# A change to a kernel

A Trainium2 kernel in raw Bass. Each change is traced through the code before it is run; then its result is given, and at the end why.

## The inputs

From the reference program:

~~~python
D_MODEL = 1024
BATCH = 1
SEQ = 512
DEPTH = 1
CHUNK = 64
HEAD_DIM = 64
N_HEADS_A = 8
N_HEADS_B = 8
WIDTH_A = N_HEADS_A * HEAD_DIM
WIDTH_B = N_HEADS_B * HEAD_DIM
Q_BLOCK = 128
LEFT_CHUNKS = 8
BAND_CHUNKS = LEFT_CHUNKS + 1
BAND = BAND_CHUNKS * CHUNK
REL_CLIP = 128
N_REL = 2 * REL_CLIP + 1
D_FF = 2816
EPS = 1e-6
N_MOD = 9
FORGET_BIAS_CENTER = 3.0
NEG_INF = -1e30
IN_SIZES = (WIDTH_A, WIDTH_A, WIDTH_A, N_HEADS_A, WIDTH_B, WIDTH_B, WIDTH_B, D_MODEL, D_MODEL)
IN_COLS = sum(IN_SIZES)
kernel_name = "hybrid_fox_chunkrel_macaron_block"
_drawn_inputs = setup_inputs
def setup_inputs(seed: int = 0) -> dict:
    key = jax.random.key(seed)
    ks = jax.random.split(key, 24)
    nrm = lambda k, shape, s: jax.random.normal(k, shape, jnp.float32) * s
    L, D = DEPTH, D_MODEL
    return {
        "x": nrm(ks[0], (BATCH, SEQ, D), 1.0),
        "c": nrm(ks[1], (BATCH, D), 1.0),
        "ada_w": nrm(ks[2], (L, D, N_MOD * D), 0.5 * D ** -0.5),
        "ada_b": nrm(ks[3], (L, N_MOD * D), 0.02),
        "norm_ffn1": 1.0 + nrm(ks[4], (L, D), 0.05),
        "ffn1_w_gate": nrm(ks[5], (L, D, D_FF), D ** -0.5),
        "ffn1_w_up": nrm(ks[6], (L, D, D_FF), D ** -0.5),
        "ffn1_w_down": nrm(ks[7], (L, D_FF, D), D_FF ** -0.5),
        "norm_mix": 1.0 + nrm(ks[8], (L, D), 0.05),
        "mix_w_in": nrm(ks[9], (L, D, IN_COLS), D ** -0.5),
        "forget_b": FORGET_BIAS_CENTER + nrm(ks[10], (L, N_HEADS_A), 0.1),
        "branch_gate_b": nrm(ks[11], (L, 2 * D), 0.02),
        "rel_bias": nrm(ks[12], (L, N_HEADS_B, N_REL), 0.5),
        "branch_w_a": nrm(ks[13], (L, WIDTH_A, D), WIDTH_A ** -0.5),
        "branch_w_b": nrm(ks[14], (L, WIDTH_B, D), WIDTH_B ** -0.5),
        "mix_w_out": nrm(ks[15], (L, D, D), D ** -0.5),
        "norm_ffn2": 1.0 + nrm(ks[16], (L, D), 0.05),
        "ffn2_w_gate": nrm(ks[17], (L, D, D_FF), D ** -0.5),
        "ffn2_w_up": nrm(ks[18], (L, D, D_FF), D ** -0.5),
        "ffn2_w_down": nrm(ks[19], (L, D_FF, D), D_FF ** -0.5),
        "final_norm": 1.0 + nrm(ks[20], (D,), 0.05),
    }
def setup_inputs(seed=0):
    import zlib
    import numpy as np
    out = dict(_drawn_inputs(seed))
    spreads = {}
    factors = {'ada_b': 4.029,
     'norm_ffn1': 7.643,
     'norm_mix': 8.0,
     'forget_b': 64.0,
     'branch_gate_b': 50.826,
     'rel_bias': 5.314,
     'norm_ffn2': 7.763}
    for name, (base, spread) in spreads.items():
        noise = np.random.default_rng([zlib.crc32(name.encode()), seed]).standard_normal(out[name].shape)
        drawn = base * np.exp(spread * noise) if base else spread * noise
        out[name] = __import__('jax').numpy.asarray(drawn.astype(out[name].dtype))
    for name, factor in factors.items():
        out[name] = (out[name] * factor).astype(out[name].dtype)
    return out
~~~

## The kernel

This version passes the check below. Parts that the changes do not touch are left out, as marked.

~~~python
from contextlib import ExitStack
import concourse.bass as bass
from concourse import mybir
ALU = mybir.AluOpType
ACT = mybir.ActivationFunctionType
F32 = mybir.dt.float32
F32R = mybir.dt.float32r
BF16 = mybir.dt.bfloat16
ds = bass.ds
P = 128
EPS = 1e-6
NEG_INF = -1e30
BIG = 3.0e38
def hybrid_block(nc, x, c, ada_w, ada_b, norm_ffn1, ffn1_w_gate, ffn1_w_up, ffn1_w_down,
                 norm_mix, mix_w_in, forget_b, branch_gate_b, rel_bias, branch_w_a, branch_w_b,
                 mix_w_out, norm_ffn2, ffn2_w_gate, ffn2_w_up, ffn2_w_down, final_norm, out):
    _, SEQ, D = x.shape
    DT = D // P
    TT = SEQ // P
    FF = ffn1_w_gate.shape[2]
    FT = FF // P
# ... lines 22 to 29 left out
    UT = 8
    FREE = 2
    START = 1
    Y_START = START + 2
    assert SEQ == 512 and DT == 8 and FT == 22 and WA == WB == 512 and REL_CLIP == 128
    PARTS = [(0, 8), (8, 8), (16, 6)]
    U_GU1 = 0
    U_DN1 = U_GU1 + 2 * FT
    U_FA = U_DN1 + 3 * DT
# ... lines 39 to 44 left out
    U_DN2 = U_GU2 + 2 * FT
    U_END = U_DN2 + 3 * DT
# ... lines 47 to 49 left out
    OFF_G = 3 * WA + HA + 3 * WB
    QKV_OFF = (OFF_A, OFF_B)
    ORDER = (1, 0)
# ... lines 53 to 59 left out
    C_NF = C_GB + 2 * DT
# ... lines 61 to 64 left out
    ADA0, ADA1, ADA2 = 4, FT // 2 - 1, DT // 2
# ... lines 66 to 69 left out
    N_FIRST = 4
    DUMMIES = 44
# ... lines 72 to 78 stand in the diff
        def sb(name, shape, dt=F32, stack=None):
            if stack is None:
                return ctx.enter_context(nc.sbuf_tensor(name, shape, dt, side="right", align_bytes=128 if shape[-1] >= P else 32))
            return stack.enter_context(nc.sbuf_tensor(name, shape, dt, align_bytes=128 if shape[-1] >= P else 32))
        def sem(name):
            return ctx.enter_context(nc.semaphore(name))
        xT = sb("xT", [P, DT, SEQ])
        hH = sb("hH", [P, DT, SEQ], F32R)
        hL = sb("hL", [P, DT, SEQ], F32R)
# ... lines 88 to 90 left out
        ident = sb("ident", [P, P])
        ones = sb("ones", [P, P])
# ... lines 93 to 95 left out
        prm = sb("prm", [P, P])
# ... lines 97 to 104 left out
        nrm = sb("nrm", [P, 5, TT])
        tmp = sb("tmp", [P, 2, SEQ])
        work = sb("work", [P, 2 * SEQ])
        ssqa = work[:, 0:SEQ]
# ... lines 109 to 123 left out
            actH = sb("actH", [P, FT, SEQ], F32R, stack=in_ffn)
# ... lines 125 to 158 left out
        modrow = tmp[0:1, 0, :]
        modrows = prm_in[0:ADA1 * AC // P, :]
        xg = adaw[:, :, :, :].rearrange("p a b n -> p (a b) n")
        at_end = ExitStack()
        with at_end:
            y = sb("y", [P, TT, D], stack=at_end)
        bank = ctx.enter_context(nc.psum_tensor("bank", [P, 8, SEQ], F32))
        B_ADA, B_SSQ, B_FA = 4, 7, 2
        B_BC = (4, 6)
        B_DOWN = (6, 5)
        B_OUT = ((1, 2, 3), (5, 6, 5))
        B_V = 4
        B_IDLE = 3
        B_LAST = 3
# ... lines 173 to 179 stand in the diff
        rels_d = nc.dram_tensor("rels_d", [HB, 16, SEQ + 8], F32, kind="Internal").ap()
        relx_d = nc.dram_tensor("relx_d", [HB, SEQ + P], F32, kind="Internal").ap()
# ... lines 182 to 218 left out
        newton = sem("newton")
# ... lines 220 to 224 left out
        ssq_ps = sem("ssq_ps")
        silu_done = [[sem(f"silu{n}_{j}") for j in range(2)] for n in range(2)]
        prod_done = [[sem(f"prod{n}_{j}") for j in range(2)] for n in range(2)]
        actH_done = [sem(f"actH_done{n}") for n in range(2)]
        actL_done = [sem(f"actL_done{n}") for n in range(2)]
# ... lines 230 to 238 stand in the diff
        fa_act = sem("fa_act")
        negF_done = sem("negF_done")
# ... lines 241 to 273 left out
        xg_done = sem("xg_done")
        yt_done = [sem(f"yt_done{e}") for e in range(2)]
        y_ready = [sem(f"y_ready{e}") for e in range(2)]
        out_sent = sem("out_sent")
# ... lines 278 to 287 left out
        def pair_of(t, k):
            return t[:, k:k + 2, :].rearrange("p a b -> p (a b)")
        def regular(u):
# ... lines 291 to 296 stand in the diff
            return HOME[u] if u in HOME else regular(u)
        def tiles_of(w, cols, n=UT, k0=0):
            return w.rearrange("a (k p) n -> p (a k) n", p=P)[:, k0:k0 + n, cols]
        def sp_load(sp, base, stride, i, k, src):
            s = (base + k) % 2
# ... lines 302 to 325 left out
        def sp_pairs(sp, br):
            offs = QKV_OFF[ORDER[br]]
            with sp.Fori(0, PAIRS // 2) as i:
                for pp in range(2):
                    for k in range(5):
                        if k < 3:
                            cols = ds(i * 2 * P + offs[k] + pp * P, P)
                        else:
                            cols = ds(i * 4 * P + OFF_G + ORDER[br] * D + (2 * pp + k - 3) * P, P)
# ... lines 335 to 340 left out
        def load_first_block(eng, b):
            for q in range(2):
                for m in range(2):
                    cols = slice(m * D + b * (AC // 2), m * D + (b + 1) * (AC // 2))
# ... lines 345 to 349 left out
        def _(sp):
# ... lines 351 to 358 left out
            def load_first_unit(u):
                r, _, _, landed_in = first_slot(u)
                sp.dma_start(r[:, :].rearrange("p (k n) -> p k n", k=UT),
                             tiles_of((ffn1_w_gate, ffn1_w_up)[u % 2], slice(u // 2 * P, (u // 2 + 1) * P))).then_inc(landed_in, 16)
# ... lines 363 to 369 left out
            for k in range(2):
                sp.wait_ge(lo_done, k + 1 + FREE)
                sp.dma_start(raw[k][:, :].rearrange("p (k n) -> p k n", k=UT),
                             tiles_of((ffn1_w_gate, ffn1_w_up)[k], slice(2 * P, 3 * P))).then_inc(raw_in[k], 16)
# ... lines 374 to 379 left out
            with sp.Fori(0, DT // 2) as i:
                for k in range(2):
                    sp_load(sp, U_OUT, 2, i, k, tiles_of(mix_w_out, ds(i * 2 * P + k * P, P)))
# ... lines 383 to 388 stand in the diff
            sp.wait_ge(out_sent, 16 * 2 * TT)
        @block.gpsimd
        def _(pool):
            pool.wait_ge(consts_v, 3)
            nc.gpsimd.affine_select(out=ident[:, :], in_=ident[:, :], compare_op=ALU.not_equal, fill=1.0, base=0,
                                    pattern=[[-1, P]], channel_multiplier=1).then_inc(ident_made, 1)
            def first_rows(b):
                pool.wait_ge(adas_in[b][0], 32)
                nc.gpsimd.tensor_scalar(adasp[:, b, :], adas[:, b, 0, :], csilu[:, 0:1], None, ALU.mult).then_inc(adasp_step, 1)
                for k in range(1, ROWS_P):
                    scaled = sqx[:, 0:AC] if k % 2 else sqx[:, AC:]
                    pool.wait_ge(adasp_step, (b * ROWS_P + k) * 2 - 1 - b)
                    nc.gpsimd.tensor_scalar(scaled, adas[:, b, k, :], csilu[:, k:k + 1], None, ALU.mult).then_inc(adasp_step, 1)
# ... lines 402 to 426 left out
            def biases_a(i):
# ... lines 428 to 434 left out
                for t in T_ORDER:
                    own = biasA[:, :, T_OFF[t] + P * t:T_OFF[t] + P * (t + 1)]
                    nc.gpsimd.affine_select(out=own, in_=own, compare_op=ALU.is_ge, fill=NEG_INF, base=0,
# ... lines 438 to 444 stand in the diff
                    for b in range(ADA0):
# ... lines 446 to 459 left out
                if n == 2:
                    pool.wait_ge(unit_done, U_FA)
# ... lines 462 to 468 left out
                    pool.wait_ge(unit_done, U_FA + 3)
# ... lines 470 to 475 left out
        def _(act):
            def wait_apart(s, v):
                act.wait_ge(s, v)
            def prep(base, stride, i, k, n=UT):
                u = base + k
                if u >= U_END:
                    return
                s = u % 2
                act.wait_ge(raw_in[s], landed(base, stride, i, k))
                if u >= 2:
                    act.wait_ge(unit_done, u - 1 + i * stride)
                nc.scalar.activation(wH[s][:, :n * P], raw[s][:, :n * P], ACT.Copy).then_inc(hi_done, 1)
# ... lines 488 to 493 left out
            def prep_home(u, units):
                act.wait_ge(raw_in[u % 2], landed(u, 0, 0, 0))
                act.wait_ge(unit_done, units)
                nc.scalar.activation(home(u)[0], raw[u % 2][:, :], ACT.Copy).then_inc(hi_done, 1)
# ... lines 498 to 510 left out
            def half_square(m, d, e, nth):
                act.wait_ge(xh_done[m], nth)
                nc.scalar.activation(tmp[:, d % 2, HALF[e]], xT[:, d, HALF[e]], ACT.Square).then_inc(sqh_done[m], 1)
            def gate_up(n, u0, ada):
# ... lines 515 to 518 left out
                def hi(i, j):
                    wait_apart(prod_done[n][j], i + 1 + START)
                    nc.scalar.activation(actH[:, ds(i * 2 + j, 1), :], pr[:, j:j + 1, :], ACT.Copy).then_inc(actH_done[n], 1)
# ... lines 522 to 529 left out
                with act.Fori(1, FT // 2) as i:
                    for k in range(4):
                        if ada and k == 3:
                            act.wait_ge(ada_step, i * DT)
                            nc.scalar.activation(adacH[:, :], adac[:, :], ACT.Copy).then_inc(ada_hi, 1)
# ... lines 535 to 539 left out
            def squares(m, j, i):
                act.wait_ge(ssqa_done[m], i * 2 + j + START)
                wait_apart(x_done[m][j], i + 1 + START)
                nc.scalar.activation(tmp[:, j:j + 1, :], xT[:, ds(i * 2 + j, 1), :], ACT.Square).then_inc(sq_done[m], 1)
# ... lines 544 to 551 stand in the diff
                                t = ds(i * 2 + k // 3, 1)
                                nc.scalar.activation(xg[:, t, :], xT[:, t, :], ACT.Copy,
# ... lines 554 to 574 stand in the diff
                act.wait_ge(ada_step, DT * (ADA1 + ADA2))
                prep_home(U_FA + 2, 0)
                half_high(1, 0, range(2, 4))
                half_square(0, DT - 1, 1, 2)
                act.wait_ge(unit_done, U_FA)
                half_high(1, 0, range(4, 6))
                prep_home(U_FA + 3, U_FA)
                half_high(1, 0, range(6, DT))
                half_high(1, 1, range(DT))
            def to_ffn():
# ... lines 585 to 590 left out
                act.wait_ge(ssqa_done[1], 4 + START)
                half_square(1, 5, 0, 1)
                act.wait_ge(ssqa_done[1], 5 + START)
# ... lines 594 to 607 left out
            def forget_exp():
                act.wait_ge(fa_act, 1)
                nc.scalar.activation(fgate[:, 1, :], fgate[:, 0, :], ACT.Exp, scale=-1.0).then_inc(fa_act, 1)
            def forget_logs():
# ... lines 612 to 614 left out
                nc.scalar.activation(fgate[:, 4, :], fgate[:, 2, :], ACT.Exp, scale=-1.0).then_inc(fa_act, 1)
            def pairs(br):
                u0 = U_MIX[br]
                def body(i, first=False):
                    for pp in range(2):
# ... lines 620 to 622 left out
                        for k, dst, sc in ((0, qHH, SCALE), (1, kHL, 1.0)):
# ... lines 624 to 627 left out
                            for other in range(2 - k):
                                for h in range(2):
                                    nc.scalar.activation(dst[head_rows(h ^ other), h, :], bank[head_rows(h), k, :], ACT.Copy,
                                                         scale=sc).then_inc(qhi, 1)
# ... lines 632 to 687 left out
            def branch(br):
# ... lines 689 to 692 left out
                with act.Fori(0, DT // 4) as i:
                    for k in range(2):
                        prep(U_BR[br], 2, i, k + 2)
                        if br == 1:
                            for e in range(2):
                                t = ds(i * 4 + 2 * k + e, 1)
                                wait_apart(yadd_done, i * 4 + (2 * k + e + 1))
                                nc.scalar.activation(hH[:, t, :], ymix[:, t, :], ACT.Copy).then_inc(yhi, 1)
# ... lines 701 to 711 left out
            for d in range(DT):
                act.wait_ge(xt_psum, d + 1)
                nc.scalar.activation(xT[:, d, :], bank[:, XT_BANK[d % 4], :], ACT.Copy).then_inc(xt_done, 1)
            act.wait_ge(prm_T, 1)
            nc.scalar.activation(prm[:, :N_PRM], bank[:, 0, :N_PRM], ACT.Copy).then_inc(prm_done, 1)
            for u in range(2):
                first_prep(u, 0)
# ... lines 719 to 725 stand in the diff
            nc.scalar.activation(fgate[:, 3, :], bank[0:HA, B_FA, :], ACT.Relu, bias=nfb[:, :], scale=-1.0).then_inc(d_free[0], 1)
            pairs(0)
# ... lines 728 to 730 left out
            with act.Fori(0, DT // 2 - 2) as i:
                for k in range(2):
                    prep(U_OUT, 2, i, k + 2)
                    squares(1, k, i)
# ... lines 735 to 745 stand in the diff
            def wait_apart(s, v, at):
                dve.wait_ge(s, v)
                V.memset(at, 0.0)
            def prep(base, stride, i, k, n=UT):
                u = base + k
                if u >= U_END:
                    return
                s = u % 2
                dve.wait_ge(hi_done, u + 1 + i * stride)
                V.tensor_tensor(wL[s][:, :n * P], raw[s][:, :n * P], f32(wH[s][:, :n * P]), ALU.subtract).then_inc(lo_done, 1)
# ... lines 756 to 775 left out
            def mean_squares(q, ts):
                if q == 0:
                    dve.wait_ge(ssq_x, TT)
                    src = ssq0[:, ts]
                else:
                    dve.wait_ge(ssq_ps, q)
                    src = bank[:, B_SSQ, ts]
                V.tensor_scalar(nrm[:, 0, ts], src, 1.0 / D, EPS, ALU.mult, ALU.add).then_inc(ms_done, 1)
            def rstd(q, ts):
                dve.wait_ge(pow_done, q + 1)
                V.scalar_tensor_tensor(out=nrm[:, 2, ts], in0=nrm[:, 1, ts], scalar=-0.5, in1=nrm[:, 1, ts],
                                       op0=ALU.mult, op1=ALU.mult).then_inc(newton, 1)
                dve.wait_ge(newton, 3 * q + 1)
                V.tensor_tensor(nrm[:, 3, ts], nrm[:, 2, ts], nrm[:, 0, ts], ALU.mult).then_inc(newton, 1)
                dve.wait_ge(newton, 3 * q + 2)
                V.scalar_tensor_tensor(out=nrm[:, 4, ts], in0=nrm[:, 3, ts], scalar=1.5, in1=nrm[:, 1, ts],
                                       op0=ALU.add, op1=ALU.mult).then_inc(newton, 1)
                dve.wait_ge(newton, 3 * q + 3)
# ... lines 794 to 831 left out
            def half_residual(m, d, e, units, b):
                dve.wait_ge(half_done[m] if e == 0 else unit_done, units)
                V.scalar_tensor_tensor(out=xT[:, d, HALF[e]], in0=bank[:, b, HALF[e]], scalar=gres[:, m, d:d + 1],
                                       in1=xT[:, d, HALF[e]], op0=ALU.mult, op1=ALU.add).then_inc(xh_done[m], 1)
# ... lines 836 to 848 left out
            def prep_home(u, n=UT):
                dve.wait_ge(hi_done, u + 1)
                h, l = home(u)
                V.tensor_tensor(l[:, :n * P], raw[u % 2][:, :n * P], f32(h[:, :n * P]), ALU.subtract).then_inc(lo_done, 1)
# ... lines 853 to 895 left out
            def gate_up(n, u0, ada):
# ... lines 897 to 905 left out
                def body(i):
                    for k in range(4):
                        j = k // 2
                        if ada and k == 3:
                            dve.wait_ge(ada_hi, i)
                            V.tensor_tensor(adacL[:, :], adac[:, :], f32(adacH[:, :]), ALU.subtract).then_inc(ada_lo, 1)
                        if k % 2:
                            product(i, j)
                        prep(u0, 4, i, k + 2)
                        if k % 2:
                            lo(i, j)
                        if ada and k < 3:
                            ada_rows(-1, i, (range(4), range(4, 7), range(7, 8))[k], AC,
                                     adac[:, :].rearrange("p (a n) -> p a n", a=1))
                        if ada and k == 3:
                            ada_row(i)
# ... lines 922 to 933 left out
            def residual(m, j, i, b, u):
                dve.wait_ge(unit_done, u)
                V.scalar_tensor_tensor(out=xT[:, ds(i * 2 + j, 1), :], in0=bank[:, b:b + 1, :],
                                       scalar=gres[:, m, ds(i * 2 + j, 1)], in1=xT[:, ds(i * 2 + j, 1), :],
                                       op0=ALU.mult, op1=ALU.add).then_inc(x_done[m][j], 1)
            def add_squares(m, j, i):
                if isinstance(i, int) and 2 * i + j == DT - 1:
                    return
                dve.wait_ge(sq_done[m], i * 2 + j + 1)
                dve.wait_ge(ssqa_done[m], i * 2 + j + START)
                V.tensor_tensor(ssqa[:, :], ssqa[:, :], tmp[:, j, :], ALU.add).then_inc(ssqa_done[m], 1)
            def down(n, m, u0, ada):
                def columns():
                    c0, c1 = ADA0 * AC // P, (ADA0 + ADA1) * AC // P
                    dve.wait_ge(ada_sum, ADA1 + 1)
                    V.tensor_tensor(mod[:, c0:c1], bank[:, B_ADA, 0:c1 - c0], prm[:, C_AB + c0:C_AB + c1], ALU.add).then_inc(mod_done, 1)
                    dve.wait_ge(mod_done, ADA1 + 1 + START)
                    V.tensor_scalar(gres[:, 0, :], mod[:, M_G[0]:M_G[0] + DT], 0.5, None, ALU.mult).then_inc(cols_done, 1)
# ... lines 952 to 954 left out
                def body(i):
                    for k in range(6):
                        if ada and isinstance(i, int) and i == 0 and k == 2:
# ... lines 958 to 965 stand in the diff
                            ada_rows(ADA1, i, range(4 * (k // 2), 4 * (k // 2) + 4), AC2, adac2[:, ds(i, 1), :])
                if ada:
# ... lines 968 to 989 stand in the diff
                prep_home(U_FA + 1)
# ... lines 991 to 993 left out
                prep_home(U_FA + 2)
# ... lines 995 to 1054 left out
            def pairs(br):
                u0 = U_MIX[br]
                def body(i, first=False):
# ... lines 1058 to 1135 left out
            def branch(br):
                u0 = U_BR[br]
                with dve.Fori(0, DT // 4) as i:
                    for k in range(2):
                        dve.wait_ge(unit_done, i * 2 + u0 + k + 1)
                        for e in range(2):
                            t = ds(i * 4 + 2 * k + e, 1)
                            dve.wait_ge(gates_done, i * 4 + (DT * br + 2 * k + e + 1))
                            if br == 0:
                                V.tensor_tensor(ymix[:, t, :], bank[:, 2 + 2 * k + e:3 + 2 * k + e, :], gbuf[:, t, :],
                                                ALU.mult).then_inc(y_done, 1)
                            else:
                                V.tensor_tensor(gbuf[:, t, :], bank[:, 2 + 2 * k + e:3 + 2 * k + e, :], gbuf[:, t, :],
                                                ALU.mult).then_inc(y_done, 1)
# ... lines 1150 to 1155 left out
                        if br == 1:
                            for e in range(2):
                                t = ds(i * 4 + 2 * k + e, 1)
                                dve.wait_ge(yhi, i * 4 + (2 * k + e + 1))
                                V.tensor_tensor(hL[:, t, :], ymix[:, t, :], f32(hH[:, t, :]), ALU.subtract).then_inc(yH_ready, 1)
# ... lines 1161 to 1165 left out
            V.memset(ident[:, :], 0.0).then_inc(consts_v, 1)
            V.memset(ones[:, :], 1.0).then_inc(consts_v, 1)
            V.memset(mhalf[:, :], -0.5).then_inc(consts_v, 1)
            dve.wait_ge(consts_v, 2)
            V.tensor_copy(onesr[:, :], ones[:, 0:2]).then_inc(onesr_made, 1)
            dve.wait_ge(c_act, 1)
            mean_squares(0, slice(0, TT))
# ... lines 1173 to 1175 left out
            V.tensor_scalar(nfb[:, :], fb[:, :], -1.0, None, ALU.mult).then_inc(fa_sem, 1)
            gate_up(0, U_GU1, True)
# ... lines 1178 to 1184 stand in the diff
                            prm[:, C_AB + N_MOD * DT - N_LAST:C_AB + N_MOD * DT], ALU.add).then_inc(mod_done, 1)
            dve.wait_ge(mod_done, ADA1 + 2 + START)
            scale_columns(2, C_N2)
            V.tensor_scalar(gres[:, 2, :], mod[:, M_G[2]:M_G[2] + DT], 0.5, None, ALU.mult).then_inc(cols_done, 1)
            pairs(0)
            V.memset(ssqa[:, :], 0.0).then_inc(cols_done, 1)
# ... lines 1191 to 1193 left out
            def out_projection(i):
                for k in range(2):
                    residual(1, k, i, k, i * 2 + U_OUT + k + 1)
                    prep(U_OUT, 2, i, k + 2)
                    add_squares(1, k, i)
            with dve.Fori(0, DT // 2 - 2) as i:
                out_projection(i)
            to_ffn()
            gate_up(1, U_GU2, False)
# ... lines 1203 to 1214 stand in the diff
            def three(o, a, b, start, stop):
                T.matmul(o, a[0], b[0], start=start, stop=False)
                T.matmul(o, a[0], b[1], start=False, stop=False)
                return T.matmul(o, a[1], b[0], start=False, stop=stop)
# ... lines 1219 to 1232 left out
            def first_sums(b):
                for n in range(2 * AC // P):
# ... lines 1235 to 1238 left out
                    cols = slice(n % (AC // P) * P, (n % (AC // P) + 1) * P)
# ... lines 1240 to 1248 left out
            def first_units():
                def tiles(u, b):
                    _, wh, wl, _ = first_slot(u)
                    pe.wait_ge(lo_done, u + 1 + FREE)
                    for t in (2 * b, 2 * b + 1):
                        pe.wait_ge(hL_done, t + 1)
                        cols = slice(t * P, (t + 1) * P)
                        ins = three(bank[:, u, :], (wh[:, cols], wl[:, cols]), (hH[:, t, :], hL[:, t, :]), t == 0, t == DT - 1)
                    if b == DT // 2 - 1:
                        ins.then_inc(unit_done, 1)
                dummies(20)
                tiles(0, 0)
# ... lines 1261 to 1274 stand in the diff
                first_sums(3)
                tiles(2, 2)
                tiles(3, 2)
                for u in range(N_FIRST):
                    tiles(u, 3)
            def part(u, b, tiles, q, e):
                pe.wait_ge(lo_done, u + 1 + FREE)
                wh, wl = home(u)
                for t in tiles:
                    pe.wait_ge(hL_done, q * DT + t + 1)
                    cols = slice(t * P, (t + 1) * P)
                    ins = three(bank[:, b, HALF[e]], (wh[:, cols], wl[:, cols]), (hH[:, t, HALF[e]], hL[:, t, HALF[e]]),
# ... lines 1287 to 1294 stand in the diff
                    pe.wait_ge(ms_done, q)
# ... lines 1296 to 1302 stand in the diff
            def half_spread(q, e):
                pe.wait_ge(diag_done, q + 1)
                for t in range(e * TT // 2, (e + 1) * TT // 2):
                    ins = T.matmul(bank[:, B_BC[e], t * P:(t + 1) * P], ones[:, :], diag[:, t, :], start=True, stop=True)
                ins.then_inc(bc_done, 1)
            def ada_sums(i):
                pe.wait_ge(ada_lo, i)
                pe.wait_ge(mod_done, i - 1 + START)
                T.matmul(bank[0:1, B_ADA, :], onesr[:, 0:1], adacH[:, :], start=True, stop=False)
                T.matmul(bank[0:1, B_ADA, :], onesr[:, 0:1], adacL[:, :], start=False, stop=True).then_inc(ada_sum, 1)
            def last_sums(cols):
                pe.wait_ge(ada_step, DT * (ADA1 + ADA2))
                for n in cols:
# ... lines 1316 to 1329 stand in the diff
            def spread():
                pe.wait_ge(diag_done, 1)
                for t in range(TT):
                    ins = T.matmul(bank[:, B_BC[0], t * P:(t + 1) * P], ones[:, :], diag[:, t, :], start=True, stop=True)
                ins.then_inc(bc_done, 1)
            def gate_up(n, u0, ada):
                def body(i, k0):
                    for k in range(k0, 4):
                        pe.wait_ge((silu_done, prod_done)[k % 2][n][k // 2], i + START)
                        h_unit(i * 4 + u0 + k, (u0 + k) % 2, bank[:, k, :]).then_inc(unit_done, 1)
                    if ada:
                        ada_sums(i)
# ... lines 1342 to 1345 left out
            def down(n, m, u0, ada):
                def body(i):
                    for k in range(6):
                        k0, cnt = PARTS[k % 3]
                        j = k // 3
                        if k % 3 == 0:
                            pe.wait_ge(x_done[m][j], i + START)
                        pe.wait_ge(actL_done[n], k0 + cnt + START)
                        u = i * 6 + u0 + k
                        pe.wait_ge(lo_done, u + 1 + FREE)
                        for q in range(cnt):
                            f = k0 + q
                            ins = three(bank[:, 5 + j, :], tile((u0 + k) % 2, q), (actH[:, f, :], actL[:, f, :]),
                                        f == 0, f == FT - 1)
                        ins.then_inc(unit_done, 1)
                        if ada and isinstance(i, int) and k == 1:
                            pe.wait_ge(modrows_in, 16)
                            pe.wait_ge(mod_done, ADA1 + START)
                            rows = ADA1 * AC // P
# ... lines 1365 to 1375 stand in the diff
                    for n in range(cnt):
                        ins = three(bank[:, 5, :], tile((u6 + k) % 2, n), (actH[:, k0 + n, :], actL[:, k0 + n, :]),
                                    k0 + n == 0, k0 + n == FT - 1)
                    ins.then_inc(unit_done, 1)
                def some(k, tiles, e, start, stop):
                    wh, wl = home(u7 + k)
                    for n in tiles:
                        f = PARTS[k][0] + n
                        cols = slice(n * P, (n + 1) * P)
# ... lines 1385 to 1401 stand in the diff
                part(*f, (0, 1), 1, 0)
# ... lines 1403 to 1420 left out
                pe.wait_ge(lo_done, U_FA + 4 + FREE)
                wh, wl = home(U_FA + 3)
                for t in range(DT):
                    cols = slice(t * P, (t + 1) * P)
                    ins = three(bank[:, B_V, :], (wh[:, cols], wl[:, cols]), (hH[:, t, :], hL[:, t, :]), t == 0, t == DT - 1)
                ins.then_inc(unit_done, 1)
            def to_ffn():
                u4 = U_OUT + 4
                pe.wait_ge(x_done[1][0], 2 + START)
                h_unit(u4, u4 % 2, bank[:, 0, :]).then_inc(unit_done, 1)
                def some(n, tiles, e):
                    wh, wl = home(u4 + 1 + n)
                    for t in tiles:
                        cols = slice(t * P, (t + 1) * P)
# ... lines 1435 to 1437 left out
                pe.wait_ge(x_done[1][1], 2 + START)
                for n in range(3):
                    pe.wait_ge(lo_done, u4 + n + 2 + FREE)
                    some(n, range(DT), 0).then_inc(half_done[1], 1)
# ... lines 1442 to 1447 left out
                pe.wait_ge(xh_done[1], 4)
# ... lines 1449 to 1456 left out
                half_squares(1, 1, 4)
                units((0, 1, 2), (4, 5), 0)
                units((3,), range(0, 6), 0)
                half_spread(4, 1)
                units(range(N_FIRST), (6, 7), 0)
                for t in (0, 2):
# ... lines 1463 to 1468 stand in the diff
                    for pp in range(2):
                        g = i * 2 + (4 * br + pp)
# ... lines 1471 to 1475 left out
                        def scores():
                            for hh in range(2):
                                pe.wait_ge(o_ready[hh], g + START)
                            for t in T_ORDER:
                                w = P * (t + 1)
                                cols = slice(t * P, (t + 1) * P)
# ... lines 1482 to 1486 left out
                                for hh in range(2):
                                    o = flat(hh)[:, T_OFF[t]:T_OFF[t] + w]
                                    T.matmul(o, qL[:, hh, cols], kHL[:, hh, :w], start=False, stop=True).then_inc(s_done, 1)
# ... lines 1490 to 1537 left out
            def branch(br):
# ... lines 1539 to 1541 left out
                with pe.Fori(0, DT // 4) as i:
                    for k in range(2):
# ... lines 1544 to 1546 left out
                        for q, e in [(q, e) for q in range(PAIRS) for e in range(2)]:
                            if k == e == 0 and q == PAIRS - 1:
                                pe.wait_ge(o_ready[1], PAIRS * (br + 1) + START)
                            cols = slice((q * 2 + e) * P, (q * 2 + e + 1) * P)
# ... lines 1551 to 1568 left out
            T.transpose(bank[:, 0, :N_PRM], prm_in[:N_PRM, :], ident[:N_PRM, :N_PRM]).then_inc(prm_T, 1)
            pe.wait_ge(onesr_made, 1)
            pe.wait_ge(xt_done, DT)
            pe.wait_ge(c_act, 1)
            first_parts(0)
# ... lines 1574 to 1580 stand in the diff
            branch(0)
            pairs(1)
            branch(1)
            with pe.Fori(0, DT // 2 - 2) as i:
                for k in range(2):
                    pe.wait_ge(x_done[1][k], i + START)
                    if k == 0:
                        pe.wait_ge(lo_done, i * 2 + U_OUT + k + 1 + FREE)
                        for q in range(DT):
                            pe.wait_ge(yH_ready, q + 1)
                            ins = three(bank[:, k, :], tile((U_OUT + k) % 2, q), (hH[:, q, :], hL[:, q, :]),
                                        q == 0, q == DT - 1)
                    else:
                        ins = h_unit(i * 2 + U_OUT + k, (U_OUT + k) % 2, bank[:, k, :])
                    ins.then_inc(unit_done, 1)
# ... lines 1596 to 1614 stand in the diff
_OUTS = [((1, 512, 1024), 'float32')]
def kernel(**inputs):
# ... lines 1617 to 1632 left out
~~~

## The check

Each version is built for the chip and then run in the instruction-level simulator with its race detector on. The run must end, and the outputs must be finite and agree with the reference within bounds. A version can fail by a data race, a semaphore race, a deadlock, NaN or inf, wrong values, a read of memory that it has not written, or a refusal by the build. The simulator fills memory that was never written with NaN and refuses most reads of bytes that still belong to an earlier tile. The race detector takes semaphore waits and drains, with what follows from them, as order. Queue order serves between TensorE's matmuls and transposes, except in the row-tile case below; on another engine it does not order a compute instruction's write after an earlier compute instruction's read, whatever the distance. It also counts as data races, when nothing orders them, two engines on one PSUM bank and 32-partition quadrant, reads included; two matmuls from different row tiles of one tiling mode into one bank and quadrant; and two Pool instructions in which different Q7 cores both read or both write the same 16 partitions, the cores being counted from each operand's start partition. A wait on an engine's compute instruction covers its earlier compute instructions. Most reads of SBUF or PSUM bytes last written under another tensor's name are refused, padding included.

## Change 1, to the kernel above

~~~diff
--- before.py
+++ after.py
@@ -72,7 +72,7 @@
     N_LAST = ADA2 * AC2 // P
     HALF = (slice(0, SEQ // 2), slice(SEQ // 2, SEQ))
     HALF_T = (slice(0, TT // 2), slice(TT // 2, TT))
-    N_NORMS = 6
+    N_NORMS = 7
     assert (ADA0 + ADA1) * AC + ADA2 * AC2 == N_MOD * D
     ctx = ExitStack()
     with ctx:
@@ -173,7 +173,7 @@
         B_ADA_START = (5, 6, 5, 6)
         B_ACC = 7
         XT_BANK = (1, 2, 5, 6)
-        Y_BANK = ((0, 1, 2, 3), (4, 5, 6, 0))
+        Y_BANK = ((0, 1, 2, 3), (4, 6, 0, 1))
         S_BANK = (2, 5)
         mod_d = nc.dram_tensor("mod_d", [1, ADA1 * AC], F32, kind="Internal").ap()
         negF_d = nc.dram_tensor("negF_d", [HA, SEQ], F32, kind="Internal").ap()
@@ -230,9 +230,9 @@
         x_done = [[sem(f"x_done{n}_{j}") for j in range(2)] for n in range(3)]
         sq_done = [sem(f"sq_done{n}") for n in range(3)]
         ssqa_done = [sem(f"ssqa_done{n}") for n in range(3)]
-        half_done = [sem(f"half_done{n}") for n in range(2)]
-        xh_done = [sem(f"xh_done{n}") for n in range(2)]
-        sqh_done = [sem(f"sqh_done{n}") for n in range(2)]
+        half_done = [sem(f"half_done{n}") for n in range(3)]
+        xh_done = [sem(f"xh_done{n}") for n in range(3)]
+        sqh_done = [sem(f"sqh_done{n}") for n in range(3)]
         ssqh_done = sem("ssqh_done")
         d_free = [sem(f"d_free{b}") for b in range(2)]
         fa_sem = sem("fa_sem")
@@ -291,6 +291,7 @@
             return wH[u % 2][:, :], wL[u % 2][:, :]
         HOME = {U_FA - 3: (pair_of(hH, 6), pair_of(hL, 6)), U_FA - 2: (pair_of(hH, 4), pair_of(hL, 4)),
                 U_FA + 2: (wH_y[1][:, :], wL_y[1][:, :]), U_FA + 3: (ptH[:, :UT * P], ptL[:, :UT * P]),
+                U_END - 3: (pair_of(hH, 6), pair_of(hL, 6)), U_END - 2: (pair_of(hH, 4), pair_of(hL, 4)),
                 U_OUT + 6: (wH_x[0][:, :], wL_x[0][:, :]), U_OUT + 7: (wH_x[1][:, :], wL_x[1][:, :]),
                 U_GU2 + 1: (wH_y[0][:, :], wL_y[0][:, :]), U_GU2 + 2: (wH_y[1][:, :], wL_y[1][:, :])}
         def home(u):
@@ -383,6 +384,8 @@
             sp_ffn(sp, ffn2_w_gate, ffn2_w_up, ffn2_w_down, U_GU2, U_DN2, False)
             for t in range(TT):
                 for e in range(2):
+                    if (t, e) == (TT - 1, 0):
+                        continue
                     sp.wait_ge(y_ready[e], t + 1)
                     cols = slice(e * SEQ, (e + 1) * SEQ)
                     sp.dma_start(out[0, t * P:(t + 1) * P, cols], y[:, t, cols]).then_inc(out_sent, 16)
@@ -438,7 +441,7 @@
                                             pattern=[[0, 2], [-1, P]], channel_multiplier=1).then_inc(biasA_masked, 1)
             pool.wait_ge(ssq_x, TT)
             for n in range(N_NORMS):
-                ts = slice(0, TT) if n in (0, N_NORMS - 1) else HALF_T[(n - 1) % 2]
+                ts = HALF_T[(n - 1) % 2] if n else slice(0, TT)
                 pool.wait_ge(ms_done, n + 1)
                 nc.gpsimd.tensor_tensor(nrm[:, 1, ts], nrm[:, 0, ts], mhalf[:, ts], ALU.pow).then_inc(pow_done, 1)
                 if n == 0:
@@ -544,8 +547,7 @@
             def down(n, m, u0):
                 def body(i):
                     for k in range(6):
-                        if not (isinstance(i, int) and n == 1 and k >= 4):
-                            prep(u0, 6, i, k + 2, PARTS[(k + 2) % 3][1])
+                        prep(u0, 6, i, k + 2, PARTS[(k + 2) % 3][1])
                         if k % 3 == 2:
                             squares(m, k // 3, i)
                             if n == 1:
@@ -554,21 +556,37 @@
                                                      scale=prm[:, ds(i * 2 + (C_NF + k // 3), 1)]).then_inc(xg_done, 1)
                 with act.Fori(0, DT // 2 - 1) as i:
                     body(i)
-                if n == 1:
-                    body(DT // 2 - 1)
-            def last_down():
-                i, u7 = DT // 2 - 1, U_FA - 3
-                prep(U_DN1, 6, i, 2, PARTS[2][1])
-                prep_home(u7, U_DN1)
-                prep_home(u7 + 1, U_DN1)
-                squares(0, 0, i)
+            def last_down(m, u0):
+                i, u7 = DT // 2 - 1, u0 + 3 * DT - 3
+                prep(u0, 6, i, 2, PARTS[2][1])
+                prep_home(u7, u0)
+                prep_home(u7 + 1, u0)
+                squares(m, 0, i)
+                if m == 2:
+                    last_scaled(DT - 2, slice(0, SEQ))
                 act.wait_ge(raw_in[(u7 + 2) % 2], landed(u7 + 2, 0, 0, 0))
                 act.wait_ge(unit_done, u7 - 1)
                 nc.scalar.activation(home(u7 + 2)[0][:, :PARTS[2][1] * P], raw[(u7 + 2) % 2][:, :PARTS[2][1] * P],
                                      ACT.Copy).then_inc(hi_done, 1)
-                prep_home(U_FA, u7)
-                act.wait_ge(ssqa_done[0], DT - 2 + START)
-                half_square(0, DT - 1, 0, 1)
+                if m == 0:
+                    prep_home(U_FA, u7)
+                act.wait_ge(ssqa_done[m], DT - 2 + START)
+                half_square(m, DT - 1, 0, 1)
+            def last_scaled(t, cols):
+                nc.scalar.activation(xg[:, t, cols], xT[:, t, cols], ACT.Copy,
+                                     scale=prm[:, C_NF + t:C_NF + t + 1]).then_inc(xg_done, 1)
+            def to_out():
+                for e in range(2):
+                    if e:
+                        half_square(2, DT - 1, e, e + 1)
+                    last_scaled(DT - 1, HALF[e])
+                    act.wait_ge(newton, 3 * (N_NORMS - 1 + e))
+                    for t in range(e * TT // 2, (e + 1) * TT // 2):
+                        act.wait_ge(yt_done[0], t + 1)
+                        nc.scalar.activation(y[:, t, :SEQ], bank[:, Y_BANK[0][t], :], ACT.Copy,
+                                             scale=nrm[:, 4, t:t + 1]).then_inc(y_ready[0], 1)
+                act.wait_ge(y_ready[0], TT)
+                act.dma_start(out[0, (TT - 1) * P:, :SEQ], y[:, TT - 1, :SEQ]).then_inc(out_sent, 16)
             def to_mix():
                 prep_home(U_FA + 1, U_FA - 2)
                 half_high(1, 0, range(0, 2))
@@ -719,7 +737,7 @@
             normed()
             gate_up(0, U_GU1, True)
             down(0, 0, U_DN1)
-            last_down()
+            last_down(0, U_DN1)
             to_mix()
             act.wait_ge(unit_done, U_FA + 1)
             nc.scalar.activation(fgate[:, 0, :], bank[0:HA, B_FA, :], ACT.Abs, bias=fb[:, :]).then_inc(fa_act, 1)
@@ -735,11 +753,8 @@
             to_ffn()
             gate_up(1, U_GU2, False)
             down(1, 2, U_DN2)
-            act.wait_ge(newton, 3 * N_NORMS)
-            for t in range(TT):
-                act.wait_ge(yt_done[0], t + 1)
-                nc.scalar.activation(y[:, t, :SEQ], bank[:, Y_BANK[0][t], :], ACT.Copy,
-                                     scale=nrm[:, 4, t:t + 1]).then_inc(y_ready[0], 1)
+            last_down(2, U_DN2)
+            to_out()
         @block.vector
         def _(dve):
             V = nc.vector
@@ -958,8 +973,7 @@
                             columns()
                         if k % 3 == 2:
                             residual(m, k // 3, i, 5 + k // 3, i * 6 + u0 + k + 1)
-                        if not (isinstance(i, int) and n == 1 and k >= 4):
-                            prep(u0, 6, i, k + 2, PARTS[(k + 2) % 3][1])
+                        prep(u0, 6, i, k + 2, PARTS[(k + 2) % 3][1])
                         if k % 3 == 2:
                             add_squares(m, k // 3, i)
                         if ada and k in (1, 3):
@@ -968,22 +982,32 @@
                     body(0)
                 with dve.Fori(int(ada), DT // 2 - 1) as i:
                     body(i)
-                if not ada:
-                    body(DT // 2 - 1)
-            def last_down():
-                i, u7 = DT // 2 - 1, U_FA - 3
+            def last_down(m, u0):
+                i, u7 = DT // 2 - 1, u0 + 3 * DT - 3
                 def ada_half(q):
                     ada_rows(ADA1, i, range(4 * q, 4 * q + 4), AC2, adac2[:, i:i + 1, :])
-                prep(U_DN1, 6, i, 2, PARTS[2][1])
+                prep(u0, 6, i, 2, PARTS[2][1])
                 prep_home(u7)
-                ada_half(0)
+                if m == 0:
+                    ada_half(0)
                 prep_home(u7 + 1)
-                residual(0, 0, i, 5, u7)
-                add_squares(0, 0, i)
+                residual(m, 0, i, 5, u7)
+                add_squares(m, 0, i)
                 prep_home(u7 + 2, PARTS[2][1])
-                prep_home(U_FA)
-                ada_half(1)
-                half_residual(0, DT - 1, 0, 1, B_DOWN[0])
+                if m == 0:
+                    prep_home(U_FA)
+                    ada_half(1)
+                half_residual(m, DT - 1, 0, 1, B_DOWN[0])
+            def to_out():
+                for e in range(2):
+                    if e:
+                        half_residual(2, DT - 1, e, U_END, B_DOWN[e])
+                    mean_squares(N_NORMS - 2 + e, HALF_T[e])
+                    rstd(N_NORMS - 2 + e, HALF_T[e])
+                    for t in range(e * TT // 2, (e + 1) * TT // 2):
+                        dve.wait_ge(yt_done[1], t + 1)
+                        V.tensor_scalar(y[:, t, SEQ:], bank[:, Y_BANK[1][t], :], nrm[:, 4, t:t + 1], None,
+                                        ALU.mult).then_inc(y_ready[1], 1)
             def to_mix():
                 mean_squares(1, HALF_T[0])
                 diagonals(1, HALF_T[0])
@@ -1178,7 +1202,7 @@
             dve.wait_ge(relx_out, 16)
             V.memset(ssqa[:, :], 0.0).then_inc(cols_done, 1)
             down(0, 0, U_DN1, True)
-            last_down()
+            last_down(0, U_DN1)
             to_mix()
             dve.wait_ge(ada_sum, ADA1 + 2)
             V.tensor_tensor(mod[:, N_MOD * DT - N_LAST:], bank[:, B_LAST, 0:N_LAST],
@@ -1203,12 +1227,8 @@
             V.memset(ssqa[:, :], 0.0).then_inc(cols_done, 1)
             dve.wait_ge(cols_done, 6)
             down(1, 2, U_DN2, False)
-            mean_squares(N_NORMS - 1, slice(0, TT))
-            rstd(N_NORMS - 1, slice(0, TT))
-            for t in range(TT):
-                dve.wait_ge(yt_done[1], t + 1)
-                V.tensor_scalar(y[:, t, SEQ:], bank[:, Y_BANK[1][t], :], nrm[:, 4, t:t + 1], None,
-                                ALU.mult).then_inc(y_ready[1], 1)
+            last_down(2, U_DN2)
+            to_out()
         @block.tensor
         def _(pe):
             T = nc.tensor
@@ -1261,14 +1281,13 @@
                 tiles(1, 0)
                 first_parts(1)
                 first_sums(1)
-                dummies(20)
+                tiles(2, 0)
+                tiles(3, 0)
                 tiles(0, 1)
                 tiles(1, 1)
-                tiles(2, 0)
                 tiles(2, 1)
                 first_parts(2)
                 first_sums(2)
-                tiles(3, 0)
                 tiles(3, 1)
                 tiles(0, 2)
                 tiles(1, 2)
@@ -1287,8 +1306,8 @@
                                 t == 0, t == DT - 1)
                 return ins
             def half_squares(m, e, q):
-                if m == 0:
-                    pe.wait_ge(ssqa_done[0], DT - 1 + START)
+                if m != 1:
+                    pe.wait_ge(ssqa_done[m], DT - 1 + START)
                 else:
                     pe.wait_ge(ssqh_done, 2 * e + 2)
                 if e:
@@ -1296,7 +1315,7 @@
                 ts = range(e * TT // 2, (e + 1) * TT // 2)
                 for t in ts:
                     T.matmul(bank[:, B_SSQ, t:t + 1], ssqa[:, t * P:(t + 1) * P], ones[:, 0:1], start=t == ts[0], stop=False)
-                pe.wait_ge(sqh_done[m], (e + 1) * (1, 3)[m])
+                pe.wait_ge(sqh_done[m], (e + 1) * (1, 3, 1)[m])
                 for t in ts:
                     ins = T.matmul(bank[:, B_SSQ, t:t + 1], tmp[:, 1, t * P:(t + 1) * P], ones[:, 0:1], start=False, stop=t == ts[-1])
                 ins.then_inc(ssq_ps, 1)
@@ -1316,14 +1335,6 @@
                     b, e = n // (AC2 // P), n % (AC2 // P)
                     ins = T.matmul(bank[:, B_LAST, n:n + 1], adac2[:, b, e * P:(e + 1) * P], ones[:, 0:1], start=True, stop=True)
                 return ins
-            def token_squares(m):
-                pe.wait_ge(ssqa_done[m], DT - 1 + START)
-                for t in range(TT):
-                    T.matmul(bank[:, B_SSQ, t:t + 1], ssqa[:, t * P:(t + 1) * P], ones[:, 0:1], start=t == 0, stop=False)
-                pe.wait_ge(sq_done[m], DT)
-                for t in range(TT):
-                    ins = T.matmul(bank[:, B_SSQ, t:t + 1], tmp[:, 1, t * P:(t + 1) * P], ones[:, 0:1], start=False, stop=t == TT - 1)
-                ins.then_inc(ssq_ps, 1)
             def dummies(n):
                 for _ in range(n):
                     T.matmul(bank[:, B_IDLE, 0:2 * P], ident[:, :].bitcast(BF16)[:, 0:P], ident[:, :].bitcast(BF16), start=True, stop=True)
@@ -1365,11 +1376,12 @@
                             T.transpose(bank[:, B_ADA, :rows], modrows, ident[:rows, :rows]).then_inc(ada_sum, 1)
                 if ada:
                     body(0)
-                with pe.Fori(int(ada), DT // 2 - int(ada)) as i:
+                with pe.Fori(int(ada), DT // 2 - 1) as i:
                     body(i)
-            def last_down():
-                i, u6, u7 = DT // 2 - 1, U_FA - 6, U_FA - 3
-                pe.wait_ge(x_done[0][0], i + START)
+            def last_down(m, u0):
+                i, u6, u7 = DT // 2 - 1, u0 + 3 * DT - 6, u0 + 3 * DT - 3
+                q = (1, 3, N_NORMS - 2)[m]
+                pe.wait_ge(x_done[m][0], i + START)
                 for k in range(3):
                     k0, cnt = PARTS[k]
                     pe.wait_ge(lo_done, u6 + k + 1 + FREE)
@@ -1385,17 +1397,23 @@
                         ins = three(bank[:, B_DOWN[e], HALF[e]], (wh[:, cols], wl[:, cols]), (actH[:, f, HALF[e]], actL[:, f, HALF[e]]),
                                     start and n == tiles[0], stop and n == tiles[-1])
                     return ins
-                pe.wait_ge(x_done[0][1], i + START)
+                pe.wait_ge(x_done[m][1], i + START)
                 for k in range(3):
                     pe.wait_ge(lo_done, u7 + k + 1 + FREE)
                     ins = some(k, range(PARTS[k][1]), 0, k == 0, k == 2)
-                ins.then_inc(half_done[0], 1)
-                pe.wait_ge(x_done[0][0], i + 1 + START)
+                ins.then_inc(half_done[m], 1)
+                pe.wait_ge(x_done[m][0], i + 1 + START)
                 some(2, range(0, 3), 1, True, False)
-                half_squares(0, 0, 1)
+                half_squares(m, 0, q)
                 some(2, range(3, 6), 1, False, False).then_inc(unit_done, 1)
+                if m == 2:
+                    for t in range(TT // 2):
+                        turned_out(0, t, range(4))
+                    for t in range(TT // 2):
+                        turned_out(1, t, range(4))
                 some(1, range(UT), 1, False, False).then_inc(unit_done, 1)
-                half_spread(1, 0)
+                if m == 0:
+                    half_spread(1, 0)
                 some(0, range(UT), 1, False, True).then_inc(unit_done, 1)
             def to_mix():
                 f, q, k = (U_FA, B_FA), (U_FA + 1, 0), (U_FA + 2, 1)
@@ -1463,6 +1481,12 @@
                     units(range(N_FIRST), (t, t + 1), 1)
                 for u in range(N_FIRST):
                     units((u,), range(4, DT), 1)
+            def turned_out(e, t, qs):
+                for q in qs:
+                    pe.wait_ge(xg_done, 4 * e + q + 1 + (e == 1 and q == 3 and t >= TT // 2))
+                    ins = T.transpose(bank[:, Y_BANK[e][t], q * P:(q + 1) * P], xg[:, 4 * e + q, t * P:(t + 1) * P], ident[:, :])
+                if q == 3:
+                    ins.then_inc(yt_done[e], 1)
             def pairs(br):
                 u0 = U_MIX[br]
                 def body(i, first=False):
@@ -1574,7 +1598,7 @@
             first_sums(0)
             gate_up(0, U_GU1, True)
             down(0, 0, U_DN1, True)
-            last_down()
+            last_down(0, U_DN1)
             to_mix()
             pe.wait_ge(qL_zeroed, 1)
             pairs(0)
@@ -1596,19 +1620,15 @@
             to_ffn()
             gate_up(1, U_GU2, False)
             down(1, 2, U_DN2, False)
-            def turned_out(e, t):
-                for q in range(4):
-                    ins = T.transpose(bank[:, Y_BANK[e][t], q * P:(q + 1) * P], xg[:, 4 * e + q, t * P:(t + 1) * P], ident[:, :])
-                ins.then_inc(yt_done[e], 1)
-            pe.wait_ge(xg_done, 4)
-            for t in range(TT):
-                turned_out(0, t)
-            token_squares(2)
-            pe.wait_ge(xg_done, DT)
-            for t in range(TT):
-                if t == TT - 1:
-                    pe.wait_ge(y_ready[0], 1)
-                turned_out(1, t)
+            last_down(2, U_DN2)
+            for t in range(TT // 2, TT):
+                turned_out(0, t, range(4))
+            half_squares(2, 1, N_NORMS - 1)
+            pe.wait_ge(y_ready[0], TT // 2)
+            for t in range(TT // 2, TT):
+                turned_out(1, t, range(3))
+            for t in range(TT // 2, TT):
+                turned_out(1, t, (3,))
 _INS = ['x', 'c', 'ada_w', 'ada_b', 'norm_ffn1', 'ffn1_w_gate', 'ffn1_w_up', 'ffn1_w_down', 'norm_mix', 'mix_w_in',
         'forget_b', 'branch_gate_b', 'rel_bias', 'branch_w_a', 'branch_w_b', 'mix_w_out', 'norm_ffn2', 'ffn2_w_gate',
         'ffn2_w_up', 'ffn2_w_down', 'final_norm']
~~~

### Trace

1. Hunks in order.
- `N_NORMS` 6→7.
- `Y_BANK[1]` becomes (4, 6, 0, 1).
- `half_done`, `xh_done` and `sqh_done` gain a third semaphore.
- `HOME` gains `U_END - 3` and `U_END - 2` in `hH`/`hL` pairs 6 and 4.
- SP skips output (3, 0), which ACT now sends.
- The Pool norm loop uses token halves for n = 1..6.
- ACT and DVE: `down` ends at trip 2, `last_down(m, u0)` serves both FFNs, and `to_out` is new.
- PE: `first_units` is reordered, `half_squares` and `last_down` are generalised, `token_squares` is removed, `turned_out` takes a list of q, and a new tail follows.

2. Units. u7 = u0+21. The loop's trips 0..2 at k = 5 prepare up to unit 6·2+5+2 = 19, `last_down` prepares 20, and homes 21, 22 and the regular slot 23 follow. PE increments `unit_done` three times in the u6 loop. Then `some(2, range(3, 6))`, `some(1)` and `some(0)` each add one, reaching u7+3 = U_END. DVE's `half_residual(2, DT - 1, e, U_END, …)` for e = 1 matches.

3. Are the new homes free? `prep_home(u7, u0)` waits `unit_done >= U_DN2`, which covers every gate/up unit, the readers of `hH` and `hL` in this FFN. DVE writes `hL` after `hi_done`, which follows that wait. The names stay `hH` and `hL`. The regular slot of u7+2 was last used by u7-2, and `act.wait_ge(unit_done, u7 - 1)` covers it.

4. Square sums for m = 2. `add_squares` runs for d = 0..6, so `ssqa_done[2]` reaches DT-1+START = 8 given its initial START. `half_square(2, 7, 0, 1)` writes `tmp[:, 1, HALF[0]]` after `ssqa_done >= 7`, by which d = 5 has been consumed. The third increment table entry `(1, 3, 1)[m]` gives `sqh_done[2] >= 1`, then 2. Each half has one square, so the counts fit.

5. Norm numbering. Earlier norms are 0..4. The new q is 5 and 6, matching `ssq_ps` 5 and 6. Pool n = 5 takes HALF_T[0] and n = 6 takes HALF_T[1], the same slices as `mean_squares(N_NORMS - 2 + e, HALF_T[e])`. `rstd` ends at `newton` 18 and 21, and ACT waits 3·(6+e), the same values. Before the second group writes `B_SSQ`, PE waits `ms_done >= 6`, which covers DVE's read of that bank for q = 5. That closes the bank 7 conflict.

6. `xg_done`. The loop gives 6, `last_scaled(6)` gives 7, and the two halves of tile 7 give 8 and 9. `turned_out(1, t, …)` asks for 8 at q = 3 when t < 2 and 9 when t ≥ 2. For t ≥ 2, q = 0..2 ask for 5..7. Each transposed column half therefore exists. ACT reaches 8 with no need of PE's later `some(1)`, so no cycle forms there.

7. PSUM banks. Halves e = 0 and 1 accumulate in 6 and 5. Early `turned_out(1, 1)` writes bank 6: its earlier reader is DVE's `half_residual` e = 0, whose `xh_done[2]` precedes `sqh_done[2]`, awaited in `half_squares(2, 0, 5)`. Bank 5 is no longer a Y bank, so the open e = 1 sum stays private. Banks 0 and 1 are reused for e = 1, t = 2 and 3, after `pe.wait_ge(y_ready[0], TT // 2)`, hence after ACT read both. Bank 4 has no other reader in this FFN on the printed lines.

8. Output DMA. ACT waits `y_ready[0] >= 4` before its own `dma_start`, so the last block is ordered. SP sends 7 blocks and ACT one: 128 = 16·2·TT. Only the full total is awaited, so sharing `out_sent` is harmless.

9. `y` is now written earlier; what lies under it? `sb` with a stack allocates on the left side; `actH` uses `stack=in_ffn`, `y` uses `stack=at_end`, opened later at outer indentation. Bytes per partition known to be needed: `xT`, `hH` and `hL` 48 KiB; `actH` 44 KiB and `actL` the same size, 88 KiB; the two-slot `raw`, `wH`, `wL` 24 KiB; `adaw` 16 KiB (seen as `xg` of 8×512 floats); `tmp` and `work` 8 KiB. That is 184 KiB, before the ada buffers (`adac`, `adacH`, `adacL` 6 KiB, `adac2` about 8 KiB) and constants. Adding 16 KiB for `y` would give over 208 KiB, the usable size the Trainium skill states for trn2. So an overlay is very likely, and the only printed left-side candidate live in the FFN is `in_ffn`. If `actH` comes first there, `y[:, t, :SEQ]` covers `actH[:, 2t, :]` and `y[:, t, SEQ:]` covers `actH[:, 2t+1, :]`. The exact addresses rest on left-out lines 109 to 158.

10. Does anything order the early `y` writes after the last reads of `actH`? ACT in `to_out`, e = 0, waits `newton >= 18` and `yt_done[0] >= 1`, then 2, and writes `y[:, 0, :SEQ]` and `y[:, 1, :SEQ]`. `newton` 18 stems from `ssq_ps` 5, issued inside `half_squares(m, 0, q)`. `yt_done[0]` is raised by `turned_out(0, t, range(4))`, which stands before `some(1, range(UT), 1, …)` and `some(0, range(UT), 1, …)`. Those read `actH[:, f, HALF[1]]` and `actL[:, f, HALF[1]]` for f = 8..15 and then 0..7. With the base overlay, `y[:, 0, :SEQ]` destroys `actH[:, 0]` while `some(0)` has yet to read it. DVE's e = 0 waits on `newton` and `yt_done[1]` 1 and 2, also raised before `some(1)`, so its writes to `actH[:, 1]` and `actH[:, 3]` are equally unordered.

11. The removed code had an ordering here. The old `newton` wait followed `token_squares(2)`, which waited `sq_done` of all 8 tiles, hence the last residual and `unit_done` U_END. Every read of `actH` was then over. In the new form only e = 1 has that, through `half_residual(…, U_END, …)`. The one escape is an unseen dead tensor of 8 KiB ahead of `actH`, as only t = 0 and 1 are written early. `V.memset(ssqa…)` between `gate_up` and `down` fits `pr` living in `work`, which makes such a tensor less likely.

12. `first_units`: `tiles(2, 0)` and `tiles(3, 0)` now precede `tiles(0, 1)` and `first_sums(2)`. They need `lo_done` up to 4+FREE and `hL_done` 2. Whether DVE prepares unit 3 before something that needs `first_sums(2)` lies in left-out lines. Banks 2 and 3 start with `start=True`, and TensorE issues dummies and tiles in order.

13. Weighing: counts, banks and norm halves close. The riskiest new access is the e = 0 write of `y` over the FFN activations while the second half of the last down tile is still read; no printed wait orders them. A detector that goes by semaphore order would report it on any schedule, and wrong values would come only after it. The forecast is a data race, held back by the unprinted allocation.

Verdict before the run: it fails with a data race (chance of passing: 33 in 100).

### Result

The version failed with a data race.

~~~text
RaceCondition: Single-core race (core 0)
READ(actH) without proper synchronization with prior op WRITE(y) which is Activation instruction #631, but this READ is only synchronized with Activation instructions through #630.
Prior Instruction I-2157 : ACT Activation wait:S[yt_done0]>=1 out=[dt.float32@y_set:[[4096, 128], [1, 512]]] in=[dt.float32@bank_set:[[4096, 128], [1, 512]], 0, dt.float32@nrm_set+16:[[20, 128], [1, 1]], 0] func=ActivationFunctionType.Copy  update:S[y_ready0]++1
Current Instruction I-7712 :  PE Matmult out=[dt.float32@bank_set+2816:[[4096, 128], [1, 256]]] in=[dt.float32r@actH_set+256:[[11264, 128], [1, 256]], dt.float32r@hH_set+3072:[[4096, 128], [1, 128]]] start_tensor_calc=False stop_tensor_calc=False tile_size=(128, 128) tile_position=(0, 0) 
~~~

## Trying a fix

Step 10 found it: Activation #631 is the t = 0 write of `y[:, t, :SEQ]`, the PE read at `actH_set+256` is `some(0)` on f = 0. Early rows must lie over `actH` tiles 16..21, already read by `some(2)`; waiting for `U_END` would forfeit the overlap.

~~~diff
--- before.py
+++ after.py
@@ -162,5 +162,5 @@
         at_end = ExitStack()
         with at_end:
-            y = sb("y", [P, TT, D], stack=at_end)
+            y = sb("y", [P, FT - 1, SEQ], stack=at_end)[:, FT - 9:, :].rearrange("p (t e) n -> p t (e n)", e=2)
         bank = ctx.enter_context(nc.psum_tensor("bank", [P, 8, SEQ], F32))
         B_ADA, B_SSQ, B_FA = 4, 7, 2
@@ -389,5 +389,5 @@
                     sp.wait_ge(y_ready[e], t + 1)
                     cols = slice(e * SEQ, (e + 1) * SEQ)
-                    sp.dma_start(out[0, t * P:(t + 1) * P, cols], y[:, t, cols]).then_inc(out_sent, 16)
+                    sp.dma_start(out[0, t * P:(t + 1) * P, cols], y[:, (t + TT // 2) % TT, cols]).then_inc(out_sent, 16)
             sp.wait_ge(out_sent, 16 * 2 * TT)
         @block.gpsimd
@@ -584,8 +584,8 @@
                     for t in range(e * TT // 2, (e + 1) * TT // 2):
                         act.wait_ge(yt_done[0], t + 1)
-                        nc.scalar.activation(y[:, t, :SEQ], bank[:, Y_BANK[0][t], :], ACT.Copy,
+                        nc.scalar.activation(y[:, (t + TT // 2) % TT, :SEQ], bank[:, Y_BANK[0][t], :], ACT.Copy,
                                              scale=nrm[:, 4, t:t + 1]).then_inc(y_ready[0], 1)
                 act.wait_ge(y_ready[0], TT)
-                act.dma_start(out[0, (TT - 1) * P:, :SEQ], y[:, TT - 1, :SEQ]).then_inc(out_sent, 16)
+                act.dma_start(out[0, (TT - 1) * P:, :SEQ], y[:, TT // 2 - 1, :SEQ]).then_inc(out_sent, 16)
             def to_mix():
                 prep_home(U_FA + 1, U_FA - 2)
@@ -1007,5 +1007,5 @@
                     for t in range(e * TT // 2, (e + 1) * TT // 2):
                         dve.wait_ge(yt_done[1], t + 1)
-                        V.tensor_scalar(y[:, t, SEQ:], bank[:, Y_BANK[1][t], :], nrm[:, 4, t:t + 1], None,
+                        V.tensor_scalar(y[:, (t + TT // 2) % TT, SEQ:], bank[:, Y_BANK[1][t], :], nrm[:, 4, t:t + 1], None,
                                         ALU.mult).then_inc(y_ready[1], 1)
             def to_mix():
~~~

With equal bases, which is likely, t = 0 and 1 land on `actH` tiles 17..20, whose last reads precede both `yt_done` increments; t = 2 and 3 land on 13..16, written only after `U_END`. The span is 42 KiB, inside `actH`'s 44. Risks are a base that differs, the sliced view failing to build, or a hidden second race; the printed counts and banks close, so a pass is likely. Chance of passing: 84 in 100.

The patched version passed the check.

The run confirms that the moved rows close the race; the bases are still not printed, so the landing tiles are inferred, and the version was not run on a chip. The patch cures the fault without a new wait, gives up none of the overlap, and moves DVE's early halves too. "Early rows must lie over `actH` tiles 16..21" is too strong: any bytes dead by then would serve.

## Why change 1 failed

The deciding rule is that TensorE's queue order does not bind ACT: a wait on an earlier TensorE instruction says nothing of the matmuls queued after it. The message shows it, and the Trainium skill's overview calls unsynchronised access to the same memory a real hazard. In the passing kernel the single `newton` wait came after `token_squares(2)`, hence after the last `down` unit. On a chip ACT could overwrite `actH` before the matmul reads it; not run.

The trace in hindsight. The forecast was right, by the true cause, which step 10 decided.

Step 9 rested on left-out allocation lines and reached the overlay from a size estimate; the message confirms it for the first half of row 0, which overlaps `actH` tile 0. Step 11's escape, a dead 8 KiB tensor ahead of `actH`, is thereby excluded, and its remark about `pr` in `work` was a guess that stays unshown. Step 12's doubt over the reordered `first_units` is settled for the simulator, because the patched version keeps that order and passes.

To carry over. When output is made to start earlier, as by splitting a tail wait into halves, list which earlier buffers the output overlays. For each part, check that its wait covers the last read of those bytes, on whatever engine.
